# A change to a kernel

A Trainium2 kernel in Tile. Each change is traced through the code before it is run; then its result is given, and at the end why.

## The inputs

From the reference program:

~~~python
D_MODEL = 2048
BATCH = 1
SEQ = 256
DEPTH = 1
D_MIX = D_MODEL
ATTN_WIDTH = D_MIX // 2
SSM_WIDTH = D_MIX - ATTN_WIDTH
DIFF_HEAD_DIM = 64
N_DIFF_HEADS = ATTN_WIDTH // (2 * DIFF_HEAD_DIM)
SSM_GROUP = 16
N_SSM_GROUPS = SSM_WIDTH // SSM_GROUP
SSM_STATE = 64
D_FF = ((8 * D_MODEL) // 3 + 255) // 256 * 256
Q_BLOCK = 128
DT_MIN = 1e-3
DT_MAX = 1e-1
LN_EPS = 1e-5
RMS_EPS = 1e-5
DEEPNORM_ALPHA = (2 * DEPTH) ** 0.25
DEEPNORM_BETA = (8 * DEPTH) ** -0.25
FFN_RES_WEIGHT = 0.5
N_SUBLAYERS = 3
IN_COLS = 3 * ATTN_WIDTH + SSM_WIDTH
kernel_name = 'hymba_style_diffattn_s5_macaron_deepnorm_adaln'
~~~

The reference program's inputs, by name, type and shape:

~~~text
x: float32 [1, 256, 2048]
c: float32 [1, 2048]
w_cond: float32 [1, 2048, 18432]
b_cond: float32 [1, 18432]
ffn1_w1: float32 [1, 2048, 5632]
ffn1_w3: float32 [1, 2048, 5632]
ffn1_w2: float32 [1, 5632, 2048]
w_in: float32 [1, 2048, 4096]
lambda_q1: float32 [1, 64]
lambda_k1: float32 [1, 64]
lambda_q2: float32 [1, 64]
lambda_k2: float32 [1, 64]
subln_g: float32 [1, 128]
ssm_a_re: float32 [1, 64, 64]
ssm_a_im: float32 [1, 64, 64]
ssm_log_dt: float32 [1, 64]
ssm_b_re: float32 [1, 64, 64, 16]
ssm_b_im: float32 [1, 64, 64, 16]
ssm_c_re: float32 [1, 64, 16, 64]
ssm_c_im: float32 [1, 64, 16, 64]
ssm_d: float32 [1, 1024]
glu_w: float32 [1, 1024, 1024]
glu_b: float32 [1, 1024]
w_out: float32 [1, 2048, 2048]
ffn2_w1: float32 [1, 2048, 5632]
ffn2_w3: float32 [1, 2048, 5632]
ffn2_w2: float32 [1, 5632, 2048]
ln_g: float32 [1, 3, 2048]
ln_b: float32 [1, 3, 2048]
~~~

## The kernel

This version passes the check below. Parts that the changes do not touch are left out, as marked.

~~~python
import math
from contextlib import ExitStack
import numpy as np
import concourse.bass as bass
import concourse.tile as tile
from concourse import mybir
from concourse.masks import make_identity
F32 = mybir.dt.float32
F32R = mybir.dt.float32r
I32 = mybir.dt.int32
AF = mybir.ActivationFunctionType
ALU = mybir.AluOpType
AX = mybir.AxisListType
D = 2048
T = 256
F = 5632
NK = D // 128
# ... lines 18 to 24 left out
NSLAB = 12
GVB = 4
CH = 1024
DL = 2
RAW = 4
AHEAD = 4
# ... lines 31 to 39 stand in the diff
Z_AT = (226, 231)
MAGIC = 12582912.0
NEG = -1.0e30
class Later:
    def __init__(self, engine):
        self.engine, self.ops = engine, []
    def __getattr__(self, name):
        def call(out, *a, **k):
# ... lines 48 to 50 left out
            self.ops.append((0.07 + n / 960.0, lambda: getattr(self.engine, name)(out, *a, **k)))
# ... lines 52 to 55 left out
class Job:
    def __init__(self, mm, src, post=None, hold=False):
        self.mm, self.src, self.hold = mm, src, hold
        self.pre, self.post = [], [post] if post else []
def tile_layer(tc, A, out):
    nc = tc.nc
    V, S, PE, SP, GP = nc.vector, nc.scalar, nc.tensor, nc.sync, nc.gpsimd
    with ExitStack() as ctx:
        sb = ctx.enter_context(tc.tile_pool(name="sb", bufs=1))
# ... lines 65 to 67 left out
        dram = ctx.enter_context(tc.tile_pool(name="dram", bufs=1, space=bass.MemoryType.DRAM))
# ... lines 69 to 72 left out
        def slab(name, dt=F32):
            return sb.tile([128, D], dt, tag="slab", name=name, bufs=NSLAB)
# ... lines 75 to 80 left out
        def cells(t):
            n = [0]
            def take(name=None, w=NG, dt=F32):
                n[0] += 1
                v = t[:, (n[0] - 1) * NG:(n[0] - 1) * NG + w]
                return v.bitcast(dt) if dt != F32 else v
# ... lines 87 to 93 stand in the diff
        for c0 in (0, 256):
            GP.affine_select(out=mask[:, c0:c0 + 128], in_=mask[:, c0:c0 + 128], compare_op=ALU.is_ge, fill=NEG,
                             base=0, pattern=[[-1, 128]], channel_multiplier=1)
        shapes = dict(cT=(NK,), bcT=(9, NK), lngT=(3, NK), lnbT=(3, NK), s5a=(3, NG), s5d=(8,), glub=(8,), sublng=(1,))
        sizes = {k: int(np.prod(v)) for k, v in shapes.items()}
        cst = sb.tile([128, sum(sizes.values())], F32, tag="cst", name="cst")
# ... lines 100 to 108 left out
        sc = sb.tile([128, NK], F32, tag="sc", name="sc")
        S.activation(sc, cT, AF.Silu)
        lam = sb.tile([128, 1], F32, tag="lam", name="lam")
        growD = dram.tile([3, D], F32, tag="growD", name="growD")
        scrA = dram.tile([8, 128, 1536], F32, tag="scrA", name="scrA")
        scrB = dram.tile([8, 128, D], F32, tag="scrB", name="scrB")
        KD = dram.tile([8, 128, 128], F32, tag="KD", name="KD")
        sD = dram.tile([1024, 4, 64], F32, tag="sD", name="sD")
        yD = dram.tile([1024, 4, 64], F32, tag="yD", name="yD")
        st = {"gv_rate": 0.0, "s5_rate": 0.0, "gv_credit": 0.0, "s5_credit": 0.0}
# ... lines 119 to 121 left out
        GS = {b: small([128, NK], f"gs{b}", 1) for b in (0, 3, 6)}
        BT = {b: small([128, NK], f"bt{b}", 1) for b in (0, 3, 6)}
# ... lines 124 to 136 left out
        def gv_step():
# ... lines 138 to 140 left out
            t = gv_tiles.pop(n)
# ... lines 142 to 148 left out
            if kt == NK - 1:
                gv_end(u, st.pop("acc"))
        def gv_end(u, a):
            kind, blk, i = u
            if kind == "p":
                ks = slice(4 * i, 4 * i + 4)
                P = {}
# ... lines 156 to 162 stand in the diff
                                           op0=ALU.add, op1=ALU.add)
                    if blk == 0:
                        V.tensor_tensor(bt, p[:, 0:4], bcT[:, blk, ks], op=ALU.add)
                    else:
# ... lines 167 to 171 left out
                    st["ready", blk, i] = True
                    if ("xT", blk, i) in st:
                        modulate(blk, i)
                stream.later(DL, total)
                stream.later(DL + 1, finish)
                return
            sub = blk // 3
# ... lines 179 to 185 stand in the diff
                                  start=False, stop=j == 3, skip_group_check=True)
                    g = w2([1, 512], "grow")
                    V.tensor_scalar(g, p, 1.0, 1.0 if sub == 1 else 0.5, op0=ALU.add, op1=ALU.mult)
                    GP.dma_start(growD[sub:sub + 1, q * 512:(q + 1) * 512], g)
                    if q == 3:
                        st["ready", blk] = True
                return go
            stream.later(DL, gate(2 * i))
            stream.later(DL + 1, gate(2 * i + 1))
        def modulate(blk, q):
            x = st.pop(("xT", blk, q))
            for k in range(4 * q, 4 * q + 4):
                put(kx(st["U"][0], k), kx(st["U"][1], k), x[:, (k % 4) * T:(k % 4 + 1) * T],
                    GS[blk][:, k:k + 1], BT[blk][:, k:k + 1], k % 2)
# ... lines 200 to 204 left out
        def drain():
# ... lines 206 to 211 left out
            while bg5 and st["s5_credit"] > 0.0:
                cost, f = bg5.pop(0)
                f()
                st["s5_credit"] -= cost
        def drain_s5():
            while bg5:
                bg5.pop(0)[1]()
# ... lines 219 to 225 left out
        def vexp(V, o, x, take, n=NG):
# ... lines 227 to 271 left out
        def cmul(V, ore, oim, ar, ai, br, bi, t1, t2, conj_im=False):
# ... lines 273 to 281 left out
        def s5_prep():
# ... lines 283 to 286 left out
            dt, mag, cs, sn, lr, li, kr, ki, u, v, r4, c4, s4, q1, q2, q3, q4 = (p2() for _ in range(17))
            W = {}
# ... lines 289 to 292 left out
            vsincos(E, sn, cs, u, p2)
            E.tensor_tensor(lr, mag, cs, op=ALU.mult)
# ... lines 295 to 310 left out
            cmul(E, q3, q4, cs, sn, cs, sn, q1, q2)
# ... lines 312 to 315 left out
            def begin():
                W["a"], W["b"], W["f"] = slab("s5w"), slab("s5w"), [pslab("s5f"), pslab("s5f")]
                W["X"] = [W["b"][:, 0:1024]] * 2
                W["est"] = W["b"][:, 1024:2048]
                GP.memset(W["b"][:, 0:1024], 0.0)
                for x in W["f"]:
                    GP.memset(x[:, 0:1280], 0.0)
                GP.dma_start(scrA[:, :, 1024:1536].rearrange("b p x -> p b x"),
                             W["b"][:, 0:512].unsqueeze(1).to_broadcast([128, 8, 512]))
                W["dI"] = W["f"][0][:, 1280:1536].rearrange("p (b x) -> p b x", b=8)
                for g in range(4):
                    sl = slice(32 * g, 32 * g + 32)
# ... lines 328 to 331 left out
            def quarter(q):
                def load():
                    GP.dma_start(W["f"][1][:, 1280:1792].rearrange("p (k x) -> p k x", k=4),
                                 A["s5bc"][:, :, q * 128:(q + 1) * 128])
                return load
            def quarter_ops(q):
                g0 = 8 * q
                def go():
                    B = [v3(W["f"][1][:, 1280:1792], i) for i in range(4)]
                    t = [v3(pool[:, 17 * NG:17 * NG + 384], i) for i in range(3)]
                    w = [[v3(W["a"], 4 * r + j) for j in range(4)] for r in range(2)]
                    c = [[v3(W["a"], 8 + 4 * r + j) for j in range(4)] for r in range(2)]
                    W["c0"] = (B[2], t[2])
                    lrb, lib = wide(lr, g0, 8, 16), wide(li, g0, 8, 16)
                    cmul(E, w[0][3], w[1][3], wide(kr, g0, 8, 16), wide(ki, g0, 8, 16), B[0], B[1], t[0], t[1])
                    E.tensor_scalar(t[2], B[3], -1.0, None, op0=ALU.mult)
                    for i in range(4):
                        if i < 3:
                            cmul(E, w[0][2 - i], w[1][2 - i], w[0][3 - i], w[1][3 - i], lrb, lib, t[0], t[1])
                        src = (B[2], t[2]) if i == 0 else (c[0][i - 1], c[1][i - 1])
                        cmul(E, c[0][i], c[1][i], src[0], src[1], lrb, lib, t[0], t[1], True)
                    bg5[0:0] = E.take()
                return go
            def pads(b):
                def go():
                    X = W["X"][b % 2].rearrange("p (r g j e h) -> p r g j e h", r=2, g=4, j=4, e=2)
                    Fv = W["f"][b % 2][:, 0:1280].rearrange("p (r g k e h) -> p r g k e h", r=2, g=4, k=5, e=2)
                    gs = slice(4 * (b % 2), 4 * (b % 2) + 4)
                    for e in range(2):
                        ps_ = slice(e * 64, e * 64 + 64)
                        for r in range(2):
                            src = W["a"][ps_, r * 512:(r + 1) * 512].rearrange("p (j g h) -> p g j h", j=4, h=16)
                            S.copy(X[ps_, r, :, :, e, :], src[:, gs])
                            src = W["a"][ps_, 1024 + r * 512:1024 + (r + 1) * 512].rearrange("p (j g h) -> p g j h",
                                                                                            j=4, h=16)
                            S.copy(Fv[ps_, r, :, 1:5, e, :], src[:, gs])
                            S.copy(Fv[ps_, r, :, 0, e, :], W["c0"][r][ps_, gs, :])
                return go
            def mats(b):
                def go():
                    X, Fb, est = W["X"][b % 2], W["f"][b % 2], W["est"]
                    for r in range(2):
                        p = psum()
                        for g in range(4):
# ... lines 376 to 383 stand in the diff
                            PE.matmul(pk[32 * g:32 * g + 32, 0:128],
                                      X[:, (r * 4 + g) * 128 + 96:(r * 4 + g) * 128 + 128],
                                      Fb[:, (r * 4 + g) * 160:(r * 4 + g) * 160 + 128],
                                      start=r == 0, stop=r == 1, tile_position=(0, 32 * g))
                    ks = small([128, 128], "ks", 2)
                    S.copy(ks, pk[:, 0:128])
                    GP.tensor_tensor(ks[:, 0:32], ks[:, 0:32], W["dI"][:, b, :], op=ALU.add)
                    GP.dma_start(KD[b], ks)
                    for j in range(4):
                        n = 128 - 32 * j
                        GP.dma_start(
                            scrA[b, 32 * j:32 * j + 32, 1024:1536].rearrange("p (g x) -> p g x", g=4)[:, :, 32 * j:128],
                            KD[b].rearrange("(g p) x -> p g x", g=4)[:, :, 0:n])
                return go
            def tables(hf):
                g0 = 16 * hf
                def go():
                    if hf == 0:
                        for k in ("a", "b", "f", "X", "est", "dI", "c0"):
                            W.pop(k)
                        W["cs"], W["rt"] = slab("tabc"), slab("tabr")
                    x = W["cs"].rearrange("p (r g c) -> p r g c", r=2, c=64)
                    R3 = W["rt"][:, 0:1024].rearrange("p (g c) -> p g c", c=64)
                    E.memset(x[:, 0, :, 0:1], 1.0)
                    E.memset(x[:, 1, :, 0:1], 0.0)
                    E.tensor_copy(R3, wide(r4, g0, 16, 64))
                    E.memset(R3[:, :, 0:1], 0.0)
                    E.tensor_copy(q1, c4)
                    E.tensor_copy(q2, s4)
                    for n in (1, 2, 4, 8, 16, 32):
                        t = [W["rt"][:, 1024 + i * 512:1024 + i * 512 + 16 * n].rearrange("p (g c) -> p g c", c=n)
                             for i in range(2)]
                        cmul(E, x[:, 0, :, n:2 * n], x[:, 1, :, n:2 * n], x[:, 0, :, 0:n], x[:, 1, :, 0:n],
                             wide(q1, g0, 16, n), wide(q2, g0, 16, n), t[0], t[1])
                        if n < 32:
                            cmul(E, q3, q4, q1, q2, q1, q2, u, v)
                            E.tensor_copy(q1, q3)
                            E.tensor_copy(q2, q4)
                    def store():
                        d = scrB[4 * hf:4 * hf + 4, :, 1280:2048].rearrange("b p (r x) -> p b r x", r=3)
                        for r in range(3):
                            src = W["cs"][:, r * 1024:(r + 1) * 1024] if r < 2 else W["rt"][:, 0:1024]
                            GP.dma_start(d[:, :, r, :], src.rearrange("p (b x) -> p b x", b=4))
                        if hf == 1:
                            W.clear()
                    bg5[0:0] = E.take() + [(0.1, store)]
                return go
# ... lines 431 to 449 left out
        class Stream:
            def __init__(self):
                self.jobs, self.q, self.raws, self.parts = [], [], {}, {}
# ... lines 453 to 455 left out
            def later(self, n, f):
                self.due.setdefault(self.done + n, []).append(f)
            def add(self, jobs):
                self.q += jobs
# ... lines 460 to 466 left out
            def split_to(self, k):
                while self.sp < min(k, len(self.q), self.limit):
                    self.load_to(self.sp + 1)
                    raw = self.raws.pop(self.sp)
                    hi = ring.tile([128, CH], F32R, tag="hi", name="hi", bufs=AHEAD)
                    lo = ring.tile([128, CH], F32R, tag="lo", name="lo", bufs=AHEAD)
                    S.copy(hi, raw)
# ... lines 474 to 477 left out
            def run(self, n):
                for _ in range(n):
                    j = self.q[self.done]
                    for f in j.pre:
                        f()
                    j.mm(*self.parts.pop(self.done))
                    for f in j.post:
                        f()
                    for f in self.due.pop(self.done, []):
                        f()
                    self.done += 1
                    if not j.hold:
                        self.split_to(self.done + AHEAD)
                        drain()
            def flush(self):
                while self.due:
                    for f in self.due.pop(min(self.due)):
                        f()
        stream = Stream()
        def pairs(name):
            return [slab(name + "h", F32R) for _ in range(2)], [slab(name + "l", F32R) for _ in range(2)]
        def kx(tiles, k, t0=0, t1=T):
            return tiles[k // 8][:, (k % 8) * T + t0:(k % 8) * T + t1]
        def put(hi, lo, src, scale, bias, on_act=0):
            f = w1([128, T], "uf")
            S.activation(f, src, AF.Identity, scale=scale, bias=bias)
            if on_act:
                S.copy(hi, f)
            else:
                V.tensor_copy(hi, f)
            V.tensor_tensor(lo, f, hi.bitcast(F32), op=ALU.subtract)
        def form_a(p, hi, lo, UH, UL, k0, first, last):
            for k in range(8):
                w = hi[:, k * 128:(k + 1) * 128]
                PE.matmul(p, w, kx(UH, k0 + k), start=first and k == 0, stop=False)
                PE.matmul(p, w, kx(UL, k0 + k), start=False, stop=False)
            for k in range(8):
                PE.matmul(p, lo[:, k * 128:(k + 1) * 128], kx(UH, k0 + k), start=False, stop=last and k == 7)
        def form_b1(p, hi, lo, AH, AL, k0, t, first, last):
            ts = slice(t * 128, t * 128 + 128)
            for i in range(2):
                w = hi[:, i * 512:(i + 1) * 512]
                PE.matmul(p, kx(AH, k0 + i, ts.start, ts.stop), w, start=first and i == 0, stop=False)
                PE.matmul(p, kx(AL, k0 + i, ts.start, ts.stop), w, start=False, stop=False)
            for i in range(2):
                PE.matmul(p, kx(AH, k0 + i, ts.start, ts.stop), lo[:, i * 512:(i + 1) * 512],
# ... lines 524 to 556 left out
        def residual(t, db, p):
            cs = slice(db * 512, (db + 1) * 512)
# ... lines 559 to 563 left out
        def ln_token(sub, t):
# ... lines 565 to 567 left out
            ve, rs = small([128, 1], "ve"), small([128, 1], "rs")
            V.tensor_scalar(ve, mv[:, 1:2], EPS, None, op0=ALU.add)
            rsqrt(rs, ve, 1, "ln")
            if sub == 2:
                gb, bb = st["gb"]
                for q in range(2):
                    cs = slice(q * 1024, (q + 1) * 1024)
# ... lines 575 to 580 left out
            for q in range(4):
                cs = slice(q * 512, (q + 1) * 512)
# ... lines 583 to 594 left out
        def affine(t, q, last):
            def go():
                gb, bb = st["gb"]
                cs = slice(q * 1024, (q + 1) * 1024)
                Y = st["X"][t][:, cs]
                V.tensor_tensor(Y, Y, gb[:, cs], op=ALU.mult)
                def add():
                    V.tensor_tensor(Y, Y, bb[:, cs], op=ALU.add)
                    if last:
                        st.pop("gb")
                stream.later(1, add)
# ... lines 606 to 608 left out
        def ffn(w13, w2, blk):
            jobs = []
            B = {}
            def mk_ko(q, f):
# ... lines 613 to 615 left out
                def mm(hi, lo):
                    if first:
                        B["ko", f] = psum()
                    for m in range(2):
                        p = B["ko", f][:, m * 256:(m + 1) * 256]
                        for k in range(4):
                            w = hi[:, m * 512 + k * 128:m * 512 + (k + 1) * 128]
                            PE.matmul(p, w, kx(st["U"][0], 4 * q + k), start=first and k == 0 and m == 0, stop=False,
                                      skip_group_check=True)
                            PE.matmul(p, w, kx(st["U"][1], 4 * q + k), start=False, stop=False, skip_group_check=True)
                    for m in range(2):
                        p = B["ko", f][:, m * 256:(m + 1) * 256]
                        for k in range(4):
                            PE.matmul(p, lo[:, m * 512 + k * 128:m * 512 + (k + 1) * 128], kx(st["U"][0], 4 * q + k),
                                      start=False, stop=last and k == 3, skip_group_check=True)
                def post():
                    if keep:
                        if q == 3:
                            up_post(B.pop(("ko", f)), f)
                        return
                    p = B.pop(("ko", f))
                    n = f - 1 - f // 4
                    if q == 0 and n % 4 == 0:
                        B["sum", n // 4] = slab("kosum") if n // 4 == 2 else pslab("kosum")
                    a = B["sum", n // 4][:, n % 4 * 512:(n % 4 + 1) * 512]
                    if q == 0:
                        S.copy(a, p)
                    else:
                        V.tensor_tensor(a, p, a, op=ALU.add)
                    if q == 3:
                        stream.later(1, lambda: up_post(a, f))
                        if f == 15:
                            for i in range(3):
                                B.pop(("sum", i))
                return Job(mm, w13[f, :, :, q * 512:(q + 1) * 512].rearrange("m p x -> p m x"), post)
            def up_post(p, slot):
                if slot == 0:
                    st["H"] = pairs("H")
                s, h = w1([128, T], "sg"), w1([128, T], "h")
                hh, hl = kx(st["H"][0], slot), kx(st["H"][1], slot)
                S.activation(s, p[:, 0:256], AF.Silu)
                def mul():
                    V.tensor_tensor(h, s, p[:, 256:512], op=ALU.mult)
                    stream.later(1, hi)
                def hi():
                    S.copy(hh, h)
# ... lines 662 to 664 left out
                stream.later(1, mul)
            def mk_up(ft, m, h, slot):
                def mm(hi, lo):
                    if m == 0 and h == 0:
                        B["ps"] = psum()
                    form_a(B["ps"][:, m * 256:(m + 1) * 256], hi, lo, *st["U"], 8 * h, h == 0, h == 1)
                def post():
                    up_post(B["ps"], slot)
                return Job(mm, halves(w13[ft, m], h), post if m and h else None)
            def mk_down(pi, db, c, nch, f):
# ... lines 675 to 678 left out
                def post():
                    cs = slice(db * 512, (db + 1) * 512)
                    if pi == 0 and db == 0:
                        st["Y"] = [slab("Y"), slab("Y")]
                    for t in range(2):
                        p, y = B["pd"][t], st["Y"][t][:, cs]
                        if pi == 0:
                            S.copy(y, p)
# ... lines 687 to 695 left out
                return Job(mm, src, post if c == nch - 1 else None)
            def load_gate():
                gv_until("ready", blk + 2)
                st["G"] = pslab("G")
                GP.dma_start(st["G"], growD[blk // 3:blk // 3 + 1, :].to_broadcast([128, D]))
            def z(t):
                def go():
                    Y, X = st["Y"][t], st["X"][t]
                    V.tensor_tensor(Y, Y, st["G"], op=ALU.mult)
                    stream.later(1, lambda: V.scalar_tensor_tensor(out=Y, in0=X, scalar=ALPHA, in1=Y,
                                                                   op0=ALU.mult, op1=ALU.add))
                    if t == 1:
                        st.pop("X")
                return go
            tail = last_block(B, lambda: st["H"], 3, blk // 3)
            for q in range(4):
                for f in range(16):
                    jobs.append(mk_ko(q, f))
                jobs[16 * q].pre.append(lambda q=q: gv_until("ready", blk, q))
            for pi, (f0, nf) in enumerate(PIECES):
                for s in range(16 if pi == 0 else 0, nf):
                    for m in range(2):
                        for h in range(2):
                            jobs.append(mk_up(f0 + s, m, h, s))
                for db in range(4):
                    for c in range(nf // 2):
                        jobs.append(mk_down(pi, db, c, nf // 2, f0 + 2 * c))
            jobs[LOAD_X].post.append(load_gate)
            for t in range(2):
                jobs[Z_AT[t]].post.append(z(t))
            return jobs
        def mixer():
            jobs = []
            M = {}
            def chain(*fs):
                def go(i=0):
                    fs[i]()
                    if i + 1 < len(fs):
                        stream.later(1, lambda: go(i + 1))
                return go
            def mk_s(t, hf):
                def mm(hi, lo):
                    if hf == 0 and t % 2 == 0:
                        M["ps", t // 2] = psum()
                    M["pt"] = p = M["ps", t // 2][:, (t % 2) * T:(t % 2 + 1) * T]
                    for k in range(8):
                        w = hi[:, k * 128:(k + 1) * 128]
                        PE.matmul(p, w, kx(st["U"][0], 8 * hf + k), start=hf == 0 and k == 0 and t % 2 == 0,
                                  stop=False, skip_group_check=True)
                        PE.matmul(p, w, kx(st["U"][1], 8 * hf + k), start=False, stop=False, skip_group_check=True)
                    for k in range(8):
                        PE.matmul(p, lo[:, k * 128:(k + 1) * 128], kx(st["U"][0], 8 * hf + k), start=False,
                                  stop=hf == 1 and k == 7, skip_group_check=True)
                def post():
                    s = w1([128, 4, 64], "sT")
# ... lines 751 to 757 stand in the diff
                            M["U4"] = slab("U4")
                        for i in range(4):
                            GP.dma_start(
                                M["U4"][32 * i:32 * i + 32, h * 1024:(h + 1) * 1024]
                                .rearrange("p (g c) -> p g c", c=64),
                                sD[h * 512:(h + 1) * 512, i, :].rearrange("(g p) c -> p g c", p=32))
                return Job(mm, halves(A["win_a"][t], hf), post if hf else None)
            def mk_qk(h, which, hf):
                def mm(hi, lo):
                    if hf == 0:
                        M["ps"] = psum()
                    form_a(M["ps"][:, 0:256], hi, lo, *st["U"], 8 * hf, hf == 0, hf == 1)
                def post():
                    if h == 0:
                        M[which] = slab(which)
                    S.copy(M[which][:, h * T:(h + 1) * T], M["ps"][:, 0:256])
                return Job(mm, halves(A["win_a"][8 + 2 * h + (which == "k")], hf), post if hf else None)
            def mk_v(db, c):
                def mm(hi, lo):
                    if c == 0:
                        M["pd"] = [psum(), psum()]
                    form_b(M["pd"], hi, lo, *st["U"], c * 2, c == 0, c == 7)
                def post():
                    if db == 0:
                        M["v"] = slab("v")
                    for t in range(2):
                        S.copy(M["v"][:, t * 1024 + db * 512:t * 1024 + (db + 1) * 512], M["pd"][t])
                return Job(mm, halves(A["win_v"][db, c // 2], c % 2), post if c == 7 else None)
            def s5_load(b):
                def go():
                    e, m = slab("s5e"), st["ph"].tile([128, D], F32, tag="s5m", name="s5m")
                    GP.dma_start(e[:, 0:1536], scrA[b])
                    GP.dma_start(m, scrB[b])
                    M["b", b] = (e, m)
                return go
            def s5_batch(b):
                X = {}
                def enter():
                    X["e"], X["m"] = e, m = M.pop(("b", b))
                    X["p"] = p = psum()
                    for r in range(2):
                        for g in range(4):
                            PE.matmul(p[:, r * 256 + g * 64:r * 256 + (g + 1) * 64],
                                      e[:, r * 512 + g * 128:r * 512 + (g + 1) * 128],
                                      M["U4"][:, (4 * b + g) * 64:(4 * b + g + 1) * 64], start=True, stop=True)
                def rot():
# ... lines 804 to 806 left out
                    X["a"], X["c"] = a, c = w2([128, 2, 256], "sa"), w2([128, 2, 256], "sb")
                    pv = X.pop("p").rearrange("p (r x) -> p r x", r=2)
# ... lines 809 to 814 left out
                    for r in range(2):
                        V.tensor_tensor_scan(c[:, r, :], X["m"][:, 1792:2048], a[:, r, :], 0.0,
                                             op0=ALU.mult, op1=ALU.add)
                def back():
                    a, c, d = X.pop("a"), X.pop("c"), w2([128, 2, 256], "sd")
# ... lines 820 to 826 stand in the diff
                                    d[:, 0, :].rearrange("p (g c) -> p g c", c=64)[:, :, 0:63], op=ALU.add)
                def leave():
                    e, m, h = X["e"], X["m"], X["h"]
                    p = psum()
                    for g in range(4):
                        o = p[:, g * 64:(g + 1) * 64]
                        PE.matmul(o, e[:, 1024 + g * 128:1024 + (g + 1) * 128],
                                  M["U4"][:, (4 * b + g) * 64:(4 * b + g + 1) * 64], start=True, stop=False)
# ... lines 835 to 850 stand in the diff
                M["yt"] = st["ph"].tile([128, D], F32, tag="s5m", name="yt")
                for t in range(8):
                    GP.dma_start(M["yt"][:, t * T:(t + 1) * T], yD[t * 128:(t + 1) * 128].rearrange("p i c -> p (i c)"))
            def gelu(ts):
                def go():
                    for t in ts:
                        S.activation(M["g"][:, t * T:(t + 1) * T].rearrange("p (c i) -> p i c", i=4),
                                     M["yt"][:, t * T:(t + 1) * T].rearrange("p (i c) -> p i c", i=4),
                                     AF.Gelu_apprx_tanh)
# ... lines 860 to 868 stand in the diff
                    V.tensor_tensor(M["gl"][0][:, cs], M["g"][:, cs], M["gh"][0][:, cs].bitcast(F32), op=ALU.subtract)
                return go
            def head(h):
                X = {}
                parts = (slice(0, 128), slice(128, 384))
                def scores():
                    q, k = M["q"], M["k"]
                    X["p"] = []
                    for c in range(2):
                        p = psum()
                        rows = slice(64 * c, 64 * c + 64)
                        PE.matmul(p[:, 0:128], q[rows, h * T:h * T + 128], k[rows, h * T:h * T + 128],
                                  start=True, stop=True)
                        PE.matmul(p[:, 128:384], q[rows, h * T + 128:h * T + 256], k[rows, h * T:(h + 1) * T],
                                  start=True, stop=True)
                        X["p"].append(p)
                def top():
                    X["pr"] = pr = st["ph"].tile([128, 2, 384], F32, tag="pr", name="pr")
                    mx = small([128, 2, 2], "mx")
                    for c, p in enumerate(X.pop("p")):
# ... lines 889 to 893 left out
                def exps():
                    pr, nb = X["pr"], X["nb"]
                    X["sm"] = sm = small([128, 2, 2], "sm")
                    for c in range(2):
                        for t, cs in enumerate(parts):
                            S.activation(pr[:, c, cs], pr[:, c, cs], AF.Exp, scale=0.125, bias=nb[:, c, t:t + 1],
                                         accum_out=sm[:, c, t:t + 1])
                def norm():
# ... lines 902 to 906 left out
                    for t, cs in enumerate(parts):
                        S.mul(pr[:, 1, cs], pr[:, 1, cs], nl[:, t:t + 1])
                def diff():
                    pr, ri = X["pr"], X["ri"]
                    for t, cs in enumerate(parts):
                        V.scalar_tensor_tensor(out=pr[:, 0, cs], in0=pr[:, 0, cs], scalar=ri[:, 0, t:t + 1],
                                               in1=pr[:, 1, cs], op0=ALU.mult, op1=ALU.add)
                def w_turn():
                    pr = X["pr"]
                    p = psum()
                    for i in range(3):
                        PE.transpose(p[:, i * 128:(i + 1) * 128], pr[:, 0, i * 128:(i + 1) * 128], ident)
                    S.copy(M["q"][:, h * T:(h + 1) * T], p[:, 0:256])
                    S.copy(M["k"][:, h * T:h * T + 128], p[:, 256:384])
                def av():
                    w = [M["q"][:, h * T:h * T + 128], M["q"][:, h * T + 128:(h + 1) * T], M["k"][:, h * T:h * T + 128]]
                    v = [M["v"][:, t * 1024 + h * 128:t * 1024 + (h + 1) * 128] for t in range(2)]
                    p = psum()
                    PE.matmul(p[:, 0:128], w[0], v[0], start=True, stop=True)
                    PE.matmul(p[:, 128:256], w[1], v[0], start=True, stop=False)
                    PE.matmul(p[:, 128:256], w[2], v[1], start=False, stop=True)
                    if h == 0:
                        M["ssq"] = small([128, 16], "ssq", 1)
                    for t in range(2):
# ... lines 931 to 951 stand in the diff
                    for h2 in range(h0, h1, 2):
                        p = psum()
                        for i in range(4):
                            h, t = h2 + i // 2, i % 2
                            PE.transpose(p[:, i * 128:(i + 1) * 128],
                                         M["v"][:, t * 1024 + h * 128:t * 1024 + (h + 1) * 128], ident)
                        for i in range(2):
                            put(kx(M["AH"], h2 + i), kx(M["AL"], h2 + i), p[:, i * 256:(i + 1) * 256], g08, 0.0, i)
                    if h1 == NH:
                        M.pop("v")
                return go
            def mk_glu(j):
                def mm(hi, lo):
                    M["ps"] = psum()
                    form_a(M["ps"][:, 0:256], hi, lo, M["gh"], M["gl"], 0, True, True)
                def post():
                    s, h = w1([128, T], "sg"), w1([128, T], "h")
                    if j == 0:
                        M["AH"], M["AL"] = pairs("A")
                    hh, hl = kx(M["AH"], 8 + j), kx(M["AL"], 8 + j)
                    S.activation(s, M["ps"][:, 0:256], AF.Sigmoid, bias=glub[:, j:j + 1])
                    def mul():
                        V.tensor_tensor(h, s, M["g"][:, j * T:(j + 1) * T], op=ALU.mult)
                        S.copy(hh, h)
                        if j == 7:
                            M.pop("g"), M.pop("gh"), M.pop("gl")
                    stream.later(1, mul)
                    stream.later(2, lambda: V.tensor_tensor(hl, h, hh.bitcast(F32), op=ALU.subtract))
                return Job(mm, halves(A["gluw"][j // 2], j % 2), post)
# ... lines 981 to 983 left out
            def mk_o(db, i):
# ... lines 985 to 989 left out
                def post():
# ... lines 991 to 995 left out
                return Job(mm, src, post if i == 7 else None)
            def load_gate():
                gv_until("ready", 5)
                st["G"] = slab("G")
                GP.dma_start(st["G"], growD[1:2, :].to_broadcast([128, D]))
                st["Y"] = st.pop("X")
                for t in range(2):
                    S.mul(st["Y"][t], st["Y"][t], ALPHA)
            def start_U():
                st.pop("U")
            g08 = small([128, 1], "g08", 1)
            V.tensor_scalar(g08, sublng, 1.0 - LAMBDA_INIT, None, op0=ALU.mult)
            jobs += [mk_s(t, hf) for hf in range(2) for t in range(8)]
            jobs += [mk_v(db, c) for db in range(2) for c in range(8)]
            for h in range(NH):
                jobs += [mk_qk(h, w, hf) for w in "qk" for hf in range(2)]
            jobs += [mk_glu(j) for j in range(8)]
            jobs += [mk_o(db, c) for db in range(4) for c in range(8)]
            for b in range(8):
                if b < 2:
                    jobs[8 + b].pre.append(s5_load(b))
# ... lines 1017 to 1029 stand in the diff
        lam_prep()
        parts = [ffn(A["f1w13"], A["f1w2"], 0), mixer(), ffn(A["f2w13"], A["f2w2"], 6)]
        for p in parts:
            stream.add(p)
        st["U"] = pairs("U")
        xT = [slab("xT"), slab("xT")]
        def load_xT(q):
            st["xT", 0, q] = x = xT[q // 2][:, (q % 2) * 1024:(q % 2 + 1) * 1024]
            SP.dma_start(x.rearrange("p (k t) -> p k t", t=T), A["xT"][:, 4 * q:4 * q + 4, :])
# ... lines 1039 to 1046 left out
        stream.limit = 0
        steps(NK)
        stream.limit = 10 ** 6
# ... lines 1050 to 1053 left out
        for i in range(64):
            n = 18 + (i + 1) * 14 // 12 if i < 12 else 32 + i - 11
            n = min(n, 64)
            stream.q[i].post.append(lambda n=n: steps(n - gv_n["done"]))
        stream.run(48)
        xT.clear()
        stream.run(16)
# ... lines 1061 to 1063 left out
        def load_x():
            st["X"] = [slab("X"), slab("X")]
            for t in range(2):
                SP.dma_start(st["X"][t], A["x"][t * 128:(t + 1) * 128, :])
        stream.q[LOAD_X].post.insert(0, load_x)
        st["gv_rate"], st["s5_rate"] = R_F1[:2]
        stream.q[LOAD_X].post.insert(0, lambda: (drain_s5(), st.update(gv_rate=R_F1[2])))
        stream.run(len(parts[0]) - 64)
        stream.flush()
        gv_until("ready", 3, 3)
# ... lines 1074 to 1076 left out
        st["U"] = pairs("U")
        def modulated(k2):
            p = turn(k2)
            for k in (2 * k2, 2 * k2 + 1):
                put(kx(st["U"][0], k), kx(st["U"][1], k), p[:, (k % 2) * T:(k % 2 + 1) * T],
                    GS[3][:, k:k + 1], BT[3][:, k:k + 1], k % 2)
        for k2 in range(4):
            modulated(k2)
        for i in range(2):
            stream.later(i, lambda i=i: [modulated(4 + 2 * i + j) for j in range(2)])
# ... lines 1087 to 1095 stand in the diff
        st["X"] = st["Y"]
        load_affine(1)
        st["U"] = pairs("U")
        xT = [slab("xT"), slab("xT")]
        def kept(k2):
# ... lines 1101 to 1106 stand in the diff
                if ("ready", 6, q) in st:
                    modulate(6, q)
        for k2 in range(2):
            kept(k2)
# ... lines 1111 to 1114 left out
        st["gv_rate"] = R_F2[0]
        stream.run(48)
        xT.clear()
        stream.run(16)
        st["gv_rate"] = R_F2[1]
        stream.run(len(parts[2]) - 64 - 24)
        load_affine(2)
        stream.run(24)
        stream.flush()
def layout(inp):
# ... lines 1125 to 1128 left out
    o["xT"] = x.T.reshape(NK, 128, T).transpose(1, 0, 2)
    o["cT"] = a["c"][0].reshape(NK, 128).T
# ... lines 1131 to 1151 left out
    o["glub"] = a["glu_b"][0].reshape(8, 128).T
    o["sublng"] = a["subln_g"][0].reshape(128, 1)
    o["lamv"] = np.stack([a[f"lambda_{n}"][0] for n in ("q1", "k1", "q2", "k2")])
# ... lines 1155 to 1161 left out
    o["s5d"] = a["ssm_d"][0].reshape(8, 128).T
    o["cst"] = np.concatenate([o.pop(k).reshape(128, -1) for k in ("cT", "bcT", "lngT", "lnbT", "s5a", "s5d", "glub",
                                                                   "sublng")], 1)
    return {k: np.ascontiguousarray(v) for k, v in o.items()}
def kernel(**inputs):
# ... lines 1167 to 1172 left out
    out = nc.dram_tensor("out_0_dram", (T, D), F32, kind="ExternalOutput").ap()
# ... lines 1174 to 1176 left out
    return r.results[0]["out_0_dram"].reshape(1, T, D)
~~~

## The check

Each version is built for the chip and then run in the instruction-level simulator with its race detector on. The run must end, and the outputs must be finite and agree with the reference within bounds. A version can fail by a data race, a semaphore race, a deadlock, NaN or inf, wrong values, a read of memory that it has not written, or a refusal by the build. The simulator fills memory that was never written with NaN and refuses most reads of bytes that still belong to an earlier tile. Tile gives a tile its slot at its first write; tiles of one tag take their slots in the order in which the code first writes them, while other ready work may be reordered; a deadlock over slots is found when the kernel is built.

## Change 1, to the kernel above

~~~diff
--- before.py
+++ after.py
@@ -31,9 +31,10 @@
 KOP = (0, 4, 8, 12)
 UNITS = ([("p", 0, q) for q in range(4)] + [("g", 2, h) for h in range(2)] + [("p", 3, q) for q in range(4)]
          + [("g", 5, h) for h in range(2)] + [("p", 6, q) for q in range(4)] + [("g", 8, h) for h in range(2)])
-R_F1 = (0.5, 0.8, 0.5)
-R_MX = (0.6, 0.3)
-R_F2 = (0.9, 0.6)
+R_F1 = (0.5, 0.95, 0.5)
+R_MX = (0.45, 0.9)
+R_F2 = (0.85, 0.6)
+R_SW = 72
 S5_AT = 20
 S5_STEP = 4
 LOAD_X = 222
@@ -87,7 +88,7 @@
             return take
         ident = sb.tile([128, 128], F32, tag="ident", name="ident")
         make_identity(nc, ident)
-        ones = sb.tile([128, 128], F32, tag="ones", name="ones")
+        ones = sb.tile([128, 1], F32, tag="ones", name="ones")
         V.memset(ones, 1.0)
         mask = sb.tile([128, 384], F32, tag="mask", name="mask")
         GP.memset(mask, 0.0)
@@ -156,7 +157,7 @@
                 def total():
                     P["p"] = psum()
                     for j in range(8):
-                        PE.matmul(P["p"][:, j:j + 1], a[:, j * 128:(j + 1) * 128], ones[:, 0:1], start=True, stop=True)
+                        PE.matmul(P["p"][:, j:j + 1], a[:, j * 128:(j + 1) * 128], ones, start=True, stop=True)
                 def finish():
                     p, gs, bt = P.pop("p"), GS[blk][:, ks], BT[blk][:, ks]
                     V.scalar_tensor_tensor(out=gs, in0=p[:, 4:8], scalar=1.0, in1=bcT[:, blk + 1, ks],
@@ -179,7 +180,7 @@
             def gate(q):
                 def go():
                     p = psum()[0:1, :]
-                    PE.matmul(p, ones[:, 0:1], a[:, (q % 2) * 512:(q % 2 + 1) * 512], start=True, stop=False,
+                    PE.matmul(p, ones, a[:, (q % 2) * 512:(q % 2 + 1) * 512], start=True, stop=False,
                               skip_group_check=True)
                     for j in range(4):
                         PE.matmul(p[:, j * 128:(j + 1) * 128], bcT[:, blk, 4 * q + j:4 * q + j + 1], ident,
@@ -376,8 +377,8 @@
                             PE.transpose(p[:, g * 128:(g + 1) * 128], X[:, (r * 4 + g) * 128:(r * 4 + g + 1) * 128],
                                          ident)
                         S.copy(est[:, r * 512:(r + 1) * 512], p)
-                    GP.dma_start(scrA[b, :, 0:1024], est)
-                    GP.dma_start(scrB[b, :, 0:1280], Fb[:, 0:1280])
+                    S.dma_start(scrA[b, :, 0:1024], est)
+                    S.dma_start(scrB[b, :, 0:1280], Fb[:, 0:1280])
                     pk = psum()
                     for g in range(4):
                         for r in range(2):
@@ -751,7 +752,7 @@
                     S.copy(s, M["pt"].rearrange("p (c i) -> p i c", i=4))
                     if t % 2:
                         M.pop(("ps", t // 2))
-                    GP.dma_start(sD[t * 128:(t + 1) * 128], s)
+                    S.dma_start(sD[t * 128:(t + 1) * 128], s)
                     if t % 4 == 3:
                         h = t // 4
                         if h == 0:
@@ -820,7 +821,7 @@
                     V.tensor_tensor(a, c, X["bc"], op=ALU.mult)
                     V.tensor_tensor(d, c, X["bs"], op=ALU.mult)
                     X["h"] = h = X["e"][:, 1536:2048].rearrange("p (r g c) -> p r g c", r=2, g=4)
-                    GP.memset(h[:, :, :, 0:1], 0.0)
+                    V.memset(h[:, :, :, 0:1], 0.0)
                     V.tensor_tensor(h[:, 0, :, 1:64], a[:, 0, :].rearrange("p (g c) -> p g c", c=64)[:, :, 0:63],
                                     d[:, 1, :].rearrange("p (g c) -> p g c", c=64)[:, :, 0:63], op=ALU.subtract)
                     V.tensor_tensor(h[:, 1, :, 1:64], a[:, 1, :].rearrange("p (g c) -> p g c", c=64)[:, :, 0:63],
@@ -835,16 +836,16 @@
                         for r in range(2):
                             PE.matmul(o, m[:, r * 640 + g * 160 + 32:r * 640 + (g + 1) * 160],
                                       h[:, r, g, 0:64], start=False, stop=r == 1)
+                    if b < 6:
+                        s5_load(b + 2)()
                     y = w1([128, 4, 64], "y4")
                     S.copy(y, p[:, 0:256].rearrange("p (g c) -> p g c", c=64))
                     for i in range(4):
-                        GP.dma_start(yD[b * 128:(b + 1) * 128, i, :].rearrange("(g p) c -> p g c", p=32),
+                        S.dma_start(yD[b * 128:(b + 1) * 128, i, :].rearrange("(g p) c -> p g c", p=32),
                                      y[32 * i:32 * i + 32])
                     X.clear()
                     if b == 7:
                         M.pop("U4")
-                    if b < 6:
-                        s5_load(b + 2)()
                 return chain(enter, rot, scan, back, leave)
             def load_y():
                 M["g"] = st["ph"].tile([128, D], F32, tag="s5m", name="g")
@@ -860,9 +861,13 @@
                     if ts[-1] == 7:
                         M.pop("yt")
                 return go
-            def g_hi():
-                M["gh"], M["gl"] = [slab("gh", F32R)], [slab("gl", F32R)]
-                S.copy(M["gh"][0], M["g"])
+            def g_hi(i):
+                def go():
+                    if i == 0:
+                        M["gh"], M["gl"] = [slab("gh", F32R)], [slab("gl", F32R)]
+                    cs = slice(i * 1024, (i + 1) * 1024)
+                    S.copy(M["gh"][0][:, cs], M["g"][:, cs])
+                return go
             def g_lo(i):
                 def go():
                     cs = slice(i * 1024, (i + 1) * 1024)
@@ -931,21 +936,27 @@
                         jk = w1([128, 128], "jk")
                         S.activation(jk, p[:, t * 128:(t + 1) * 128], AF.Square,
                                      accum_out=M["ssq"][:, 2 * h + t:2 * h + t + 1])
-                        S.copy(v[t], p[:, t * 128:(t + 1) * 128])
+                    V.tensor_copy(M["v"].rearrange("p (t x) -> p t x", t=2)[:, :, h * 128:(h + 1) * 128],
+                                  p[:, 0:256].rearrange("p (t x) -> p t x", t=2))
                     X.clear()
                     if h == NH - 1:
                         M.pop("q"), M.pop("k")
                 return chain(scores, top, exps, norm, diff, w_turn, av)
-            def o_norm(h0, h1):
+            def o_scale(h0, h1):
                 def go():
                     n = 2 * (h1 - h0)
                     ve, rs = small([128, n], "ove"), small([128, n], "ors")
                     V.tensor_scalar(ve, M["ssq"][:, 2 * h0:2 * h1], 1.0 / 128.0, EPS, op0=ALU.mult, op1=ALU.add)
                     rsqrt(rs, ve, n, "o")
+                    M["rs", h0] = rs
+                return go
+            def o_norm(h0, h1):
+                def go():
+                    rs = M.pop(("rs", h0))
                     for h in range(h0, h1):
                         for t in range(2):
                             o = M["v"][:, t * 1024 + h * 128:t * 1024 + (h + 1) * 128]
-                            S.mul(o, o, rs[:, 2 * (h - h0) + t:2 * (h - h0) + t + 1])
+                            V.tensor_scalar(o, o, rs[:, 2 * (h - h0) + t:2 * (h - h0) + t + 1], None, op0=ALU.mult)
                 return go
             def o_turn(h0, h1):
                 def go():
@@ -1017,13 +1028,13 @@
                 jobs[S5_AT + S5_STEP * b].pre.append(s5_batch(b))
             e = S5_AT + S5_STEP * 7 + 5
             jobs[e].post.append(load_y)
-            jobs[e + 3].post.append(chain(gelu(range(4)), gelu(range(4, 8)), g_hi, g_lo(0), g_lo(1)))
+            jobs[e + 2].post.append(chain(*(gelu(range(2 * i, 2 * i + 2)) for i in range(4)), g_hi(0), g_lo(0), g_hi(1), g_lo(1)))
             for h in range(NH):
-                jobs[36 + 4 * h].pre.append(head(h))
+                jobs[37 + 4 * h].pre.append(head(h))
             jobs[64].post.append(start_U)
-            jobs[65].post.append(chain(o_norm(0, 4), o_turn(0, 4), o_norm(4, 6), o_turn(4, 6)))
-            jobs[71].post.append(chain(o_norm(6, 8), o_turn(6, 8)))
-            jobs[68].post.append(load_gate)
+            jobs[63].post.append(chain(o_scale(0, 6), o_norm(0, 6), o_turn(0, 2), o_turn(2, 4), o_turn(4, 6)))
+            jobs[72].post.append(chain(o_scale(6, 8), o_norm(6, 8), lambda: None, o_turn(6, 8)))
+            jobs[76].post.append(load_gate)
             return jobs
         open_phase("ph0")
         fill, rest = s5_prep()
@@ -1087,9 +1098,9 @@
         stream.later(2, affines)
         new_stats()
         st["gv_rate"] = R_MX[0]
-        stream.run(64)
+        stream.run(R_SW)
         st["gv_rate"] = R_MX[1]
-        stream.run(40)
+        stream.run(104 - R_SW)
         stream.flush()
         gv_until("ready", 6, 0)
         open_phase("ph2")
@@ -1101,6 +1112,12 @@
             p = turn(k2)
             q = k2 // 2
             x = xT[q // 2][:, (k2 % 4) * 512:(k2 % 4 + 1) * 512]
+            if ("ready", 6, q) in st:
+                for i in range(2):
+                    k = 2 * k2 + i
+                    put(kx(st["U"][0], k), kx(st["U"][1], k), p[:, i * T:(i + 1) * T],
+                        GS[6][:, k:k + 1], BT[6][:, k:k + 1], i)
+                return
             S.copy(x, p)
             if k2 % 2:
                 st["xT", 6, q] = xT[q // 2][:, (q % 2) * 1024:(q % 2 + 1) * 1024]
~~~

### Trace

1. The diff, in order:
- Rates R_F1, R_MX and R_F2 change; R_SW = 72 is new.
- `ones` shrinks from [128,128] to [128,1]; `total` and `gate` pass it whole.
- `mats` stores to scrA and scrB from ScalarE's queue.
- `mk_s` stores to sD from ScalarE's queue.
- `back` clears `h[:, :, :, 0:1]` on VectorE.
- `leave` calls `s5_load(b + 2)` before the y stores, which move to ScalarE's queue.
- `g_hi` is split into two halves of 1024 columns.
- `av` copies both PSUM halves to `M["v"]` with one VectorE copy.
- `o_norm` is split: `o_scale` reads `M["ssq"]` and leaves `M["rs", h0]`; `o_norm` scales v on VectorE.
- The job positions of gelu, heads, norms, turns and gate load move.
- `stream.run` splits 72 and 32.
- `kept` gains a direct `put` from PSUM.

2. `ones`. A [128,1] tile is a legal stationary operand in `gate` (K=128, M=1) and a one-column moving operand in `total`. Both printed readers took column 0 only. Any reader in the left-out lines (`lam_prep` among them) cannot be checked.

3. DMA queues. Can the ScalarE stores overtake the GP loads of scrA, scrB, sD and yD? Issue order would not protect them: the Trainium skill's page on DMA bandwidth and descriptors says two DMAs are unordered without a completion wait. These DRAM buffers are Tile tiles, however, so each read gets a semaphore wait on its recorded writers. The transfers are F32 to F32 with no cast or accumulate, which hardware descriptor generation allows.

4. `V.memset` on h. It writes column 0 of each 64-column run in e[:,1536:2048]. `enter` loads only e[:,0:1536], and the two tensor ops write columns 1 to 63. Each run is therefore fully written before `leave` reads `h[:, r, g, 0:64]`. F32 in SBUF is legal there.

5. Earlier `s5_load`. Does it need one more slab slot because `X.clear()` has not run? `leave` binds `e, m, h` as locals, and these survived `X.clear()` in the old order too. All matmuls reading e and m stand before the new call. The number of live slabs at that call is unchanged.

6. S5 and gelu timing. Batch 7 enters in the pre of job 20+28=48: enter 48, rot 49, scan 50, back 51, leave 52. `load_y` is in the post of e=53, after the yD stores. The gelu chain starts at 55: pairs of t at 55, 56, 57, 58, then `g_hi(0)` 59, `g_lo(0)` 60, `g_hi(1)` 61, `g_lo(1)` 62. The first glu matmul is job 64. `gh` halves 0:1024 and 1024:2048 are each written before their `g_lo`, so this part holds.

7. Head timing. `run` executes, for one index, pre, mm, `for f in j.post`, and only then `self.due.pop(self.done, [])`. A chain begun in the pre of job n runs its part 0 at once, in that pre, and each later part i from due[n+i]. `head` has seven parts: scores 0, top 1, exps 2, norm 3, diff 4, w_turn 5, av 6.
- Head 0 starts at 37, so its av is in due[43]. Job 35 holds the post that copies its k, so q and k are there.
- Head 4 starts at 53; av in due[59].
- Head 5 starts at 57; av in due[63].
- Head 7 starts at 65; av in due[71].

8. Are the readers of `ssq` behind these? There are 16 `mk_s`, 16 `mk_v` and 32 `mk_qk` jobs, so index 63 is the last qk job. `jobs[63].post` holds `chain(o_scale(0, 6), ...)`, whose first part runs at once in the post. `o_scale(0, 6)` reads `M["ssq"][:, 0:12]`. Columns 10 and 11 are written by `accum_out=M["ssq"][:, 2 * h + t:2 * h + t + 1]` for h=5, inside due[63]. In `run`, due[63] follows the post of job 63. The read is thus traced before the write.

9. Could anything else have filled columns 10 and 11? `M["ssq"] = small([128, 16], "ssq", 1)` is made at head 0, and the printed lines only write two columns per head. By the post of job 63, heads 0 to 4 have written columns 0 to 9. No memset of it is printed, and the name is new at head 0. Tile derives dependencies from traced order: it makes head 5's later accumulator write wait for this read, not the reverse. The reordering freedom cannot repair it. Before the change, head 5 started at 56 (av at 62) and `o_norm(4,6)` ran at 67, so the columns were ready.

10. Consequence. The VectorE op `V.tensor_scalar(ve, M["ssq"][:, 2 * h0:2 * h1], ...)` takes 12 columns, two of them never written. The simulator's fill there is NaN. The placement of `small` is in left-out lines, but either way the bytes are not this tile's data.

11. Second chain. `o_scale(6, 8)` is in the post of job 72, after due[71] of head 7: closed by one index. `o_turn(0, 2)` falls in due[65], and `M["AH"]` is made in the post of job 64, `if j == 0`. `o_turn(6, 8)` falls in due[75], while `mk_o` starts at 72; its chunk order is in left-out lines, so that stays undecided.

12. The merged copy. `M["v"]` viewed as [128,2,1024] and sliced by 128 gives [128,2,128], matching `p[:, 0:256]` in the same view. One PSUM input, SBUF output: legal. The Square activations read the same bank, and the Trainium skill's PSUM page makes two engines in one bank a collision, but it is a tile's bank, and Tile serialises it. The following `V.tensor_scalar` with a [128,1] scalar is legal.

13. `kept`. The direct branch writes both k of the pair from p with GS[6] and BT[6], guarded by `("ready", 6, q) in st`. If readiness arrives between the even and odd k2 of one q, the first half would be left in xT only; `gv_until` covers q=0, and for the rest the intervening lines are left out. This is possible, not certain.

14. Ranking. The `ssq` read in step 8 is certain on every schedule and comes in the mixer, before `kept`. It should be met first as a read of never-written bytes; NaN is its effect downstream and the nearest alternative label.

Verdict before the run: it reads memory that it has not written, or goes out of bounds (chance of passing: 4 in 100).

### Result

The version read memory that it had not written, or went out of bounds.

~~~text
RuntimeError: Attempt to read data for sbuf tensor ssq_10798 (id: 1411) accessed memory that's partially uninitialized
~~~

## Trying a fix

Step 8 found it. The message names tile `ssq`, partly uninitialized: `o_scale(0, 6)` in the post of job 63 reads its columns 0 to 11, while head 5 writes 10 and 11 in due[63]. The chain has to start one job later; `o_scale(6, 8)` already follows due[71].

~~~diff
--- before.py
+++ after.py
@@ -1033,5 +1033,5 @@
                 jobs[37 + 4 * h].pre.append(head(h))
             jobs[64].post.append(start_U)
-            jobs[63].post.append(chain(o_scale(0, 6), o_norm(0, 6), o_turn(0, 2), o_turn(2, 4), o_turn(4, 6)))
+            jobs[64].post.append(chain(o_scale(0, 6), o_norm(0, 6), o_turn(0, 2), o_turn(2, 4), o_turn(4, 6)))
             jobs[72].post.append(chain(o_scale(6, 8), o_norm(6, 8), lambda: None, o_turn(6, 8)))
             jobs[76].post.append(load_gate)
~~~

Head 5's accumulator writes and its copy into v in due[63] now precede both `o_scale` at 64 and `o_norm` at 65. The turns fall in due[66] to due[68], and the last still lands where `o_turn(4, 6)` stood before the change, ahead of `mk_o` at 72. The tile counts stay the same. The remaining risk is `o_turn(6, 8)` in due[75], because the chunk order of `mk_o` is left out, and a split readiness in `kept`. Chance of passing: 80 in 100.

The patched version passed the check.

The run confirms that starting the chain on job 64 closes the uninitialized read; the patched version was not run on a chip. The patch cures the fault at its source and adds no wait beyond the one on head 5. The chain did not have to start a whole job later, as the try says: its start queued with `stream.later(0, ...)` from the post of job 63 would also be traced behind head 5's av, which is already in due[63] by then (not run). It gives up one job of lead for the chain of heads 0 to 5. Every other part of the change stays, and `o_scale(6, 8)` in the post of job 72 needs no mending.

## Why change 1 failed

The code decides: a post of one job runs before that job's due list, and the traced order sets the dependency, so Tile makes the later accumulator write wait for the read and not the reverse. Before the change the reader of head 5's columns, `o_norm(4, 6)`, ran in due[67], five jobs after their writer in due[62]. The write was therefore traced first, and Tile made the read wait for it.

On a chip (not run) head 5 would be scaled from leftover bytes in SBUF, so the harm is real.

The trace in hindsight. Step 8 decided it, with the job counts of step 7; steps 9 and 10 follow the two missing columns, and all four hold. Step 4 is wrong in one detail: the load of e[:,0:1536] is issued in `s5_load`, by `GP.dma_start(e[:, 0:1536], scrA[b])`, and `enter` only takes the tiles and runs matmuls on them; its conclusion stands. Steps 2, 11 and 13 rested partly on left-out lines. The patched version keeps the shrunken `ones`, the placement of `o_turn(6, 8)` in due[75] and the direct branch in `kept`, so none of them failed its check. That run does not show whether readiness could arrive between the two k2 of one q under other rates.

To carry over. When a deferred chain is moved or its group of heads is widened, compute the job index at which the last producer runs and the consumer's own, and at an equal index check whether `run` goes through the posts or the due list first.
